# A change to a kernel

A Trainium2 kernel in Tile. Each change is traced through the code before it is run; then its result is given, and at the end why.

## The inputs

From the reference program:

~~~python
D_MODEL = 1024
BATCH = 1
SEQ = 512
DEPTH = 2
N_MIXERS = 4
EXPAND = 2
D_INNER = EXPAND * D_MODEL
EPS = 1e-6
SSD_HEAD_DIM = 64
SSD_HEADS = D_INNER // SSD_HEAD_DIM
SSD_GROUPS = 8
SSD_HPG = SSD_HEADS // SSD_GROUPS
SSD_STATE = 128
SSD_CONV = 5
SSD_CHUNK = 128
SSD_CONV_DIM = D_INNER + 2 * SSD_GROUPS * SSD_STATE
SSD_PROJ = D_INNER + SSD_CONV_DIM + 2 * SSD_HEADS
GLA_HEADS = 4
GLA_DK = D_MODEL // 2 // GLA_HEADS
GLA_DV = D_INNER // GLA_HEADS
GLA_RANK = 16
GLA_NORMALIZER = 16.0
GLA_CHUNK = 64
GLA_QK = GLA_HEADS * GLA_DK
GLA_PROJ = 2 * GLA_QK + 2 * D_INNER + 2 * GLA_RANK
HY_ORDER = 2
HY_SHORT = 3
HY_EMB = 33
HY_BANDS = (HY_EMB - 1) // 2
HY_FFN = 64
HY_INNER = 2
HY_FAST_PCT = 0.3
HY_SLOW_PCT = 1.5
HY_TARGET = 1e-2
HY_PROJ = (HY_ORDER + 2) * D_INNER
HY_FILT = 2 * HY_ORDER * D_INNER
ML_HEADS = 4
ML_DH = D_INNER // ML_HEADS
ML_DK = ML_DH // 2
ML_CONV = 5
ML_CHUNK = 64
ML_PROJ = 3 * D_INNER + 4 * ML_HEADS
DEPTH_2 = 1
CONV_CH = D_MODEL // 2
def setup_inputs(seed=0):
    out = dict(first_inputs(seed))
    for name, value in second_inputs(seed + 1).items():
        if name != "x":
            out[name + "_2"] = value
    return out
def setup_inputs(seed=0):
    import zlib
    import numpy as np
    out = dict(_drawn_inputs(seed))
    spreads = {}
    factors = {'ssd_d': 5.594,
     'ssd_gnorm': 3.005,
     'gla_norm': 3.199,
     'gla_b_gate': 8.0,
     'gla_onorm': 6.421,
     'norm_mix_g_2': 6.617,
     'conv_b_2': 4.364,
     'conv_ln_g_2': 7.59,
     'conv_ln_b_2': 8.0,
     'q_norm_g_2': 8.0,
     'kv_norm_g_2': 8.0,
     'norm_xattn_g_2': 8.0,
     'norm_mem_g_2': 8.0,
     'norm_mlp_g_2': 10.12,
     'final_norm_g_2': 7.969}
    for name, (base, spread) in spreads.items():
        noise = np.random.default_rng([zlib.crc32(name.encode()), seed]).standard_normal(out[name].shape)
        drawn = base * np.exp(spread * noise) if base else spread * noise
        out[name] = jnp.asarray(drawn.astype(out[name].dtype))
    for name, factor in factors.items():
        out[name] = (out[name] * factor).astype(out[name].dtype)
    return out
~~~

## The kernel

This version passes the check below. Parts that the changes do not touch are left out, as marked.

~~~python
import math
import numpy as np
from contextlib import ExitStack, contextmanager
import concourse.bass as bass
import concourse.tile as tile
from concourse import mybir
from concourse.masks import make_identity
from concourse._compat import with_exitstack
F32 = mybir.dt.float32
F32R = mybir.dt.float32r
I32 = mybir.dt.int32
U32 = mybir.dt.uint32
AF = mybir.ActivationFunctionType
ALU = mybir.AluOpType
PSUM = bass.MemoryType.PSUM
DRAM = bass.MemoryType.DRAM
P = 128
S = 512
NT = 4
D = 1024
KD = 8
EPS = 1e-6
BIG = 1.0e30
EARLY = 60
WSP = 4
PMM = 3
class Cols:
    def __init__(self, kb, items):
        self.kb = kb
        self.at = {}
        rows = 0
        for name, ap, n in items:
            self.at[name] = rows
            rows += n
        nt = (rows + P - 1) // P
        self.cols = kb.const.tile([P, nt * P], F32, name="cols")
        self.todo = [[] for _ in range(nt)]
        for name, ap, n in items:
            r = self.at[name]
            d = 0
            while d < n:
                t, o = divmod(r + d, P)
                m = min(n - d, P - o)
                self.todo[t].append((o, m, ap[d : d + m]))
                d += m
    def load(self, tiles=None):
        nc, kb = self.kb.nc, self.kb
        for t, parts in enumerate(self.todo):
            if tiles is not None and t not in tiles:
                continue
            raw = kb.act.tile([P, P], F32, tag="colraw", name="colraw", bufs=2)
            used = max(o + m for o, m, _ in parts)
            for o, m, ap in parts:
                nc.scalar.dma_start(raw[o : o + m], ap)
            ps = kb.psc.tile([P, P], F32, tag="sc", name="colps")
            nc.tensor.transpose(ps[:, :used], raw[:used], kb.ident[:used, :used])
            nc.scalar.copy(self.cols[:, t * P : t * P + used], ps[:, :used])
    def __call__(self, name, i=0):
        c = self.at[name] + i
        return self.cols[:, c : c + 1]
class KB:
    def __init__(self, ctx, tc, I, out):
        self.tc, self.nc, self.I, self.out = tc, tc.nc, I, out
        nc = self.nc
        pool = lambda name, bufs, **k: ctx.enter_context(tc.tile_pool(name=name, bufs=bufs, **k))
        self.const = pool("const", 1)
        self.wraw = pool("wraw", 2)
        self.wsp = pool("wsp", WSP)
        self.act = pool("act", 1)
        self.pmm = pool("pmm", PMM, space=PSUM)
        self.psc = pool("psc", 8 - PMM, space=PSUM)
        self.dram = pool("dram", 1, space=DRAM)
        self.ident = self.const.tile([P, P], F32, name="ident")
        make_identity(nc, self.ident)
        self.ones = self.const.tile([P, P], F32, name="ones")
        nc.gpsimd.memset(self.ones, 1.0)
        self.mhalf = self.const.tile([P, 8], F32, name="mhalf")
        nc.gpsimd.memset(self.mhalf, -0.5)
        self.hT = self.const.tile([P, KD, S], F32, name="hT")
        self.uh = self.const.tile([P, KD, S], F32R, name="uh")
        self.ul = self.const.tile([P, KD, S], F32R, name="ul")
    def chunk_mask(self, pool):
        nc = self.nc
        m = pool.tile([P, S], F32, name="chmask")
        nc.gpsimd.memset(m, 1.0)
        nc.gpsimd.memset(m.rearrange("p (c l) -> p c l", l=P)[:, :, 0:1], 0.0)
        return m
    def early(self):
        return self.tc.high_priority(offset=EARLY)
    @contextmanager
    def later(self, n):
        self.tc.cur_priority += n
        yield
        self.tc.cur_priority -= n
    def load_w(self, src, k):
        raw = self.wraw.tile([P, 2048], F32, tag="w", name="wraw")
        n = src.shape[1]
        v = raw[:, : k * n].rearrange("p (k n) -> p k n", n=n)
        with self.early():
            self.nc.sync.dma_start(v, src.rearrange("(k p) n -> p k n", p=P))
        return v
    def split(self, v):
        nc = self.nc
        k, n = v.shape[1], v.shape[2]
        hi = self.wsp.tile([P, 1024], F32R, tag="wh", name="whi")[:, : k * n].rearrange("p (k n) -> p k n", n=n)
        lo = self.wsp.tile([P, 1024], F32R, tag="wl", name="wlo")[:, : k * n].rearrange("p (k n) -> p k n", n=n)
        with self.early():
            nc.scalar.copy(hi, v)
            nc.vector.tensor_tensor(out=lo, in0=v, in1=hi.bitcast(F32), op=ALU.subtract)
        return hi, lo
    def mm3(self, out, ah, al, bh, bl, start, stop):
        nc = self.nc
        nc.tensor.matmul(out, lhsT=ah, rhs=bh, start=start, stop=False)
        nc.tensor.matmul(out, lhsT=ah, rhs=bl, start=False, stop=False)
        nc.tensor.matmul(out, lhsT=al, rhs=bh, start=False, stop=stop)
    def chan(self, W, c0, m, emit, xh=None, xl=None, k=KD):
# ... lines 117 to 120 left out
        for i0 in range(0, m, per):
# ... lines 122 to 124 left out
            for j0 in range(0, g, step):
                gg = min(step, g - j0)
                hi, lo = self.split(raw[:, :, j0 * P : (j0 + gg) * P])
                for j in range(gg):
                    ps = self.pmm.tile([P, S], F32, tag="mm", name="mmps")
# ... lines 130 to 133 left out
    def tok(self, W, c0, emit, xh=None, xl=None, k=KD, width=256):
# ... lines 135 to 142 left out
        for t in range(nt):
            ps = self.pmm.tile([P, S], F32, tag="mm", name="mmps")
# ... lines 145 to 149 left out
    def hilo(self, hi, lo, src, scale):
        nc = self.nc
        nc.scalar.activation(hi, src, AF.Copy, scale=scale) if not isinstance(scale, float) or scale != 1.0 else nc.scalar.copy(hi, src)
        if isinstance(scale, float) and scale == 1.0:
            nc.vector.tensor_tensor(out=lo, in0=src, in1=hi.bitcast(F32), op=ALU.subtract)
        else:
            nc.vector.scalar_tensor_tensor(out=lo, in0=src, scalar=scale, in1=hi.bitcast(F32),
                                           op0=ALU.mult, op1=ALU.subtract)
    def sums(self, acc):
        nc = self.nc
        n = acc.shape[1] // P
        ps = self.psc.tile([P, NT, 2], F32, tag="sc", name="stps")
        for j in range(n):
            nc.tensor.matmul(ps[:, j, 0:1], lhsT=acc[:, j * P : (j + 1) * P], rhs=self.ones[:, 0:1], start=True, stop=True)
        return ps[:, :n, 0]
    def power(self, dst, src):
        self.nc.gpsimd.tensor_tensor(out=dst, in0=src, in1=self.mhalf[:, : src.shape[1]], op=ALU.pow)
    def rstd_from_sums(self, acc, width, name):
        nc = self.nc
        sm = self.sums(acc)
        n = sm.shape[1]
        ms = self.act.tile([P, n], F32, tag="ms", name="ms", bufs=2)
        nc.vector.tensor_scalar(out=ms, in0=sm, scalar1=1.0 / width, scalar2=EPS, op0=ALU.mult, op1=ALU.add)
        rs = self.const.tile([P, n], F32, name=name)
        self.power(rs, ms)
        return rs
    def row_bcast(self, rs, dst):
        nc = self.nc
        n = rs.shape[1]
        ps = self.psc.tile([P, S], F32, tag="sc", name="rbps")
        for j in range(n):
            nc.tensor.matmul(ps[:, j * P : (j + 1) * P], lhsT=rs[:, j : j + 1].to_broadcast([P, P]), rhs=self.ident,
                             start=True, stop=True)
        nc.scalar.copy(dst, ps[:, : n * P])
    def squares(self, src, acc, first, scale=1.0):
        nc = self.nc
        if first:
            nc.scalar.activation(acc, src, AF.Square, scale=scale)
        else:
            sq = self.act.tile([P, S], F32, tag="sq", name="sq")
            nc.scalar.activation(sq, src, AF.Square, scale=scale)
            nc.vector.tensor_tensor(out=acc, in0=acc, in1=sq, op=ALU.add)
    def norm(self, gname, name):
        acc = self.act.tile([P, S], F32, tag="nacc", name="nacc", bufs=2)
        for k in range(KD):
            self.squares(self.hT[:, k, :], acc, k == 0)
            self.hilo(self.uh[:, k, :], self.ul[:, k, :], self.hT[:, k, :], self.cols(gname, k))
        rs = self.rstd_from_sums(acc, D, name)
        R = self.const.tile([P, S], F32, tag="R", name="R")
        self.row_bcast(rs, R)
        rh = self.const.tile([P, NT], F32, name=name + "h")
        self.nc.vector.tensor_scalar(out=rh, in0=rs, scalar1=0.5, scalar2=None, op0=ALU.mult)
        return rs, rh, R
    def load_x(self, x, gname):
        nc = self.nc
        xr = x.rearrange("(t p) d -> t p d", p=P)
        st = self.const.tile([P, 3, NT], F32, name="xstat")
        xt, xs = [], []
        for t in range(NT):
            a = self.wsp.tile([P, D], F32, tag="wh", name="xt")
            nc.sync.dma_start(a, xr[t])
            xt.append(a)
        for t in range(NT):
            b = self.wsp.tile([P, D], F32, tag="wl", name="xs")
            nc.scalar.activation(b, xt[t], AF.Square, accum_out=st[:, 0, t : t + 1])
            nc.vector.tensor_scalar(out=st[:, 1, t : t + 1], in0=st[:, 0, t : t + 1], scalar1=1.0 / D, scalar2=EPS,
                                    op0=ALU.mult, op1=ALU.add)
            nc.gpsimd.tensor_tensor(out=st[:, 2, t : t + 1], in0=st[:, 1, t : t + 1], in1=self.mhalf[:, 0:1], op=ALU.pow)
            nc.vector.tensor_scalar(out=b, in0=xt[t], scalar1=st[:, 2, t : t + 1], scalar2=None, op0=ALU.mult)
            xs.append(b)
        for k in range(KD):
            ps = self.psc.tile([P, S], F32, tag="sc", name="xps")
            for t in range(NT):
                nc.tensor.transpose(ps[:, t * P : (t + 1) * P], xs[t][:, k * P : (k + 1) * P], self.ident)
            self.hilo(self.uh[:, k, :], self.ul[:, k, :], ps, self.cols(gname, k))
        for k in range(KD):
            ps = self.psc.tile([P, S], F32, tag="sc", name="xps")
            for t in range(NT):
                nc.tensor.transpose(ps[:, t * P : (t + 1) * P], xt[t][:, k * P : (k + 1) * P], self.ident)
            nc.scalar.copy(self.hT[:, k, :], ps)
    def out_proj(self, W, r0, parts):
        nc = self.nc
        ks = [(h, l, i) for h, l in parts for i in range(h.shape[1])]
        k = len(ks)
        per = 2048 // (k * P)
        for i0 in range(0, KD, per):
            raw = self.load_w(W[r0 : r0 + k * P, i0 * P : (i0 + per) * P], k)
            step = 1024 // (k * P)
            for j0 in range(0, per, step):
                hi, lo = self.split(raw[:, :, j0 * P : (j0 + step) * P])
                for j in range(step):
                    m = i0 + j0 + j
                    ps = self.pmm.tile([P, S], F32, tag="mm", name="ops")
                    for kk, (yh, yl, i) in enumerate(ks):
                        self.mm3(ps, hi[:, kk, j * P : (j + 1) * P], lo[:, kk, j * P : (j + 1) * P],
                                 yh[:, i, :], yl[:, i, :], kk == 0, kk == k - 1)
                    nc.vector.tensor_tensor(out=self.hT[:, m, :], in0=ps, in1=self.hT[:, m, :], op=ALU.add)
class SSD:
    G = 8
    def __init__(self, kb):
        self.kb = kb
        self.nc = kb.nc
        I = kb.I
        self.W = I["ssd_w_in"][0]
        self.Wo = I["ssd_w_out"][0]
    def prepare(self, ctx):
        kb, nc = self.kb, self.nc
        pool = lambda name, bufs, **k: ctx.enter_context(kb.tc.tile_pool(name=name, bufs=bufs, **k))
        self.p1 = pool("ssd1", 1)
        self.p2 = pool("ssd2", 2)
        c = self.p1
        self.chmask = kb.chunk_mask(c)
        n = 160 + 32
        self.cw = c.tile([P, n], F32, name="cw")
        a = kb.cols.at["ssd_conv_w"]
        nc.vector.tensor_scalar(out=self.cw, in0=kb.cols.cols[:, a : a + n], scalar1=0.5, scalar2=None, op0=ALU.mult)
    def steps(self):
        kb, nc, I = self.kb, self.nc, self.kb.I
        c = self.p1
        hb = c.tile([64, 2], F32, name="hb")
        nc.scalar.dma_start(hb[:, 0:1], I["ssd_dt_bias"][0].rearrange("d h -> (d h)").unsqueeze(1))
        nc.scalar.dma_start(hb[:, 1:2], I["ssd_a_log"][0].rearrange("d h -> (d h)").unsqueeze(1))
        self.dbc = c.tile([P, 32], F32, name="dbc")
        nc.scalar.dma_start(self.dbc, I["ssd_d"][0].partition_broadcast(P))
        raw = kb.wraw.tile([P, KD, 64], F32, tag="w", name="dtraw")
        nc.sync.dma_start(raw, self.W[:, 6144:6208].rearrange("(k p) n -> p k n", p=P))
        hi, lo = kb.split(raw)
        ps = kb.pmm.tile([64, S], F32, tag="mm", name="dtps")
# ... lines 278 to 280 left out
        t = lambda nm: c.tile([64, S], F32, tag=tg.get(nm, "e0"), name=nm, bufs=1 if nm in tg else 5)
# ... lines 282 to 296 left out
        ea = c.tile([64, 1], F32, name="ea")
# ... lines 298 to 300 left out
        tot = c.tile([64, NT], F32, name="tot")
# ... lines 302 to 306 left out
        self.cumd = kb.dram.tile([64, S], F32, name="cumd")
# ... lines 308 to 313 left out
        et = c.tile([64, NT], F32, name="et")
# ... lines 315 to 319 left out
        for nm, src in (("nlb", tb), ("ec", ta), ("wt", wt)):
            ps = kb.psc.tile([P, NT, 64], F32, tag="sc", name="dtt")
            for j in range(NT):
                nc.tensor.transpose(ps[:, j, :], src[:, j * P : (j + 1) * P], kb.ident[:64, :64])
            o = c.tile([P, NT, 64], F32, name=nm)
# ... lines 325 to 327 left out
        dg = c.tile([64, NT, 64], F32, name="dg")
        nc.vector.tensor_tensor(out=dg, in0=et.unsqueeze(2).to_broadcast([64, NT, 64]),
                                in1=kb.ident[:64, :64].unsqueeze(1).to_broadcast([64, NT, 64]), op=ALU.mult)
        ps = kb.psc.tile([P, NT, 64], F32, tag="sc", name="etps")
        nc.tensor.matmul(ps, lhsT=kb.ones[:64], rhs=dg, start=True, stop=True)
        self.et = c.tile([P, NT, 64], F32, name="etb")
        nc.vector.tensor_copy(self.et, ps)
    def conv(self, ct, ps, acc):
        kb, nc = self.kb, self.nc
        w = lambda j: self.cw[:, j * 32 + ct : j * 32 + ct + 1]
        xp = self.p2.tile([P, S + 4], F32, tag="xp", name="xp")
# ... lines 339 to 347 left out
    def project_xbc(self, g):
        kb, nc = self.kb, self.nc
        outs = {}
        def xbc(key, ct):
            def f(i, ps):
                o = self.p2.tile([P, S], F32, tag=f"xc{key}{i}", name=f"xc{key}", bufs=1 if key == "x" else 2)
                self.conv(ct + i, ps, o)
                outs[key, i] = o
            return f
# ... lines 357 to 360 left out
    def transposes(self, st):
        kb, nc = self.kb, self.nc
        xt = st["xt"] = self.p2.tile([P, NT, 256], F32, tag="xtok", name="xtok")
        bt = st["bt"] = self.p2.tile([P, NT, P], F32, tag="btok", name="btok", bufs=1)
        for src, dst in ((st["B"], bt), (st["x"][0], xt[:, :, 0:P]), (st["x"][1], xt[:, :, P:])):
            ps = kb.psc.tile([P, NT, P], F32, tag="sc", name="xtp")
            for t in range(NT):
                nc.tensor.transpose(ps[:, t, :], src[:, t * P : (t + 1) * P], kb.ident)
            nc.scalar.copy(dst, ps)
    def project_z(self, st):
        kb, nc = self.kb, self.nc
        zs = st["zs"] = self.p2.tile([P, NT, 256], F32, tag="zs", name="zs")
        def z(t, ps):
            th = self.p2.tile([P, 256], F32, tag="zth", name="zth")
            nc.scalar.activation(th, ps, AF.Tanh, scale=0.5)
            nc.vector.scalar_tensor_tensor(out=zs[:, t, :], in0=th, scalar=1.0, in1=ps, op0=ALU.add, op1=ALU.mult)
        kb.tok(self.W, 256 * st["g"], z)
    def decays(self, st):
# ... lines 379 to 381 left out
        for h in range(4):
            es = []
            for d in range(2):
                row = 32 * d + h0 + h
                e = self.p1.tile([P, NT, P], F32, tag=f"e{d}", name="e", bufs=5 if d == 0 else 2)
# ... lines 387 to 395 left out
    def scan_a(self, st):
        kb, nc = self.kb, self.nc
        g, xt, bt, B, C = (st[k] for k in ("g", "xt", "bt", "B", "C"))
        h0 = 4 * g
        h4 = lambda a: a.rearrange("p (h d) -> p h d", d=64)
        cb = kb.psc.tile([P, NT, P], F32, tag="sc", name="cbps")
        for c in range(NT):
            nc.tensor.matmul(cb[:, c, :], lhsT=B[:, c * P : (c + 1) * P], rhs=C[:, c * P : (c + 1) * P], start=True, stop=True)
        cbs = self.p1.tile([P, NT, P], F32, tag="cbs", name="cbs")
        nc.scalar.copy(cbs, cb)
        sa = st["sa"] = self.p1.tile([P, NT, S], F32, tag="sa", name="sa")
        def delta(c, d0, d1):
            xw = self.p2.tile([P, 2, 4, 64], F32, tag="ti", name="xw")
            nd = d1 - d0
            wv = self.wt.rearrange("p c (d h) -> p c d h", d=2)[:, c, d0:d1, h0 : h0 + 4]
            nc.vector.tensor_tensor(out=xw[:, d0:d1], in0=h4(xt[:, c, :]).unsqueeze(1).to_broadcast([P, nd, 4, 64]),
                                    in1=wv.unsqueeze(3).to_broadcast([P, nd, 4, 64]), op=ALU.mult)
            ps = kb.psc.tile([P, 2, 256], F32, tag="sc", name="dsps")
            nc.tensor.matmul(ps[:, d0:d1, :], lhsT=bt[:, c, :], rhs=xw[:, d0:d1], start=True, stop=True)
            return ps
        def carry(dst, src, d, c, ps):
            e = self.et[:, c, 32 * d + h0 : 32 * d + h0 + 4].unsqueeze(2).to_broadcast([P, 4, 64])
            nc.vector.tensor_tensor(out=h4(dst), in0=h4(src), in1=e, op=ALU.mult)
            nc.vector.tensor_tensor(out=dst, in0=ps, in1=dst, op=ALU.add)
        L = lambda c: sa[:, c, 0:256]
# ... lines 421 to 433 left out
    def scan_b(self, st):
        kb, nc = self.kb, self.nc
        g, xt, C, sa, zs, ms = (st[k] for k in ("g", "xt", "C", "sa", "zs", "m"))
        h0 = 4 * g
        h4 = lambda a: a.rearrange("p (h d) -> p h d", d=64)
        ss = self.p2.tile([P, NT], F32, tag="ss", name="ss")
        yg = zs
        for c in range(NT):
            xd = self.p2.tile([P, 256], F32, tag="xd", name="xdsk")
            nc.gpsimd.tensor_tensor(out=h4(xd), in0=h4(xt[:, c, :]),
                                    in1=self.dbc[:, h0 : h0 + 4].unsqueeze(2).to_broadcast([P, 4, 64]), op=ALU.mult)
            d0, d1 = (1 if c == 0 else 0), (1 if c == NT - 1 else 2)
            cs = kb.psc.tile([P, 2, 256], F32, tag="sc", name="csps")
            nc.tensor.matmul(cs[:, d0:d1, :], lhsT=C[:, c * P : (c + 1) * P],
                             rhs=sa[:, c, :].rearrange("p (d n) -> p d n", d=2)[:, d0:d1, :], start=True, stop=True)
            ti = self.p2.tile([P, 2, 256], F32, tag="ti", name="ti")
            nd = d1 - d0
            ev = self.ec.rearrange("p c (d h) -> p c d h", d=2)[:, c, d0:d1, h0 : h0 + 4]
            nc.vector.tensor_tensor(out=ti.rearrange("p d (h e) -> p d h e", e=64)[:, d0:d1],
                                    in0=cs.rearrange("p d (h e) -> p d h e", e=64)[:, d0:d1],
                                    in1=ev.unsqueeze(3).to_broadcast([P, nd, 4, 64]), op=ALU.mult)
            for d in range(d0, d1):
                nc.gpsimd.tensor_tensor(out=xd, in0=xd, in1=ti[:, d, :], op=ALU.add)
            yp = kb.psc.tile([P, 256], F32, tag="sc", name="yps")
            for h in range(4):
                nc.tensor.matmul(yp[:, h * 64 : (h + 1) * 64], lhsT=ms[h][:, c, :], rhs=xt[:, c, h * 64 : (h + 1) * 64],
                                 start=True, stop=True)
            y = yg[:, c, :]
            nc.vector.tensor_tensor(out=xd, in0=yp, in1=xd, op=ALU.add)
            nc.vector.scalar_tensor_tensor(out=y, in0=xd, scalar=0.5, in1=zs[:, c, :], op0=ALU.mult, op1=ALU.mult)
            nc.scalar.activation(ti[:, 0, :], y, AF.Square, accum_out=ss[:, c : c + 1])
        rv = self.p2.tile([P, NT], F32, tag="rv", name="rv")
        nc.vector.tensor_scalar(out=rv, in0=ss, scalar1=1.0 / 256, scalar2=EPS, op0=ALU.mult, op1=ALU.add)
        nc.gpsimd.tensor_tensor(out=rv, in0=rv, in1=kb.mhalf[:, :NT], op=ALU.pow)
        for c in range(NT):
            nc.scalar.activation(yg[:, c, :], yg[:, c, :], AF.Copy, scale=rv[:, c : c + 1])
        yh = self.p2.tile([P, 2, S], F32R, tag="yh", name="yh", bufs=3)
        yl = self.p2.tile([P, 2, S], F32R, tag="yl", name="yl", bufs=3)
        for i in range(2):
            ps = kb.psc.tile([P, S], F32, tag="sc", name="ytp")
            for c in range(NT):
                nc.tensor.transpose(ps[:, c * P : (c + 1) * P], yg[:, c, i * P : (i + 1) * P], kb.ident)
            kb.hilo(yh[:, i, :], yl[:, i, :], ps, kb.cols("ssd_gnorm", 2 * g + i))
        return yh, yl
    def run(self):
        kb = self.kb
        with ExitStack() as ctx:
            self.prepare(ctx)
            done = []
# ... lines 483 to 495 left out
class GLA:
    def __init__(self, kb):
        self.kb = kb
        self.nc = kb.nc
        self.W = kb.I["gla_w_in"][0]
        self.Wo = kb.I["gla_w_out"][0]
    def prepare(self, ctx):
        kb, nc, I = self.kb, self.nc, self.kb.I
        pool = lambda name, bufs, **k: ctx.enter_context(kb.tc.tile_pool(name=name, bufs=bufs, **k))
        self.p1 = pool("gla1", 1)
        self.p2 = pool("gla2", 2)
        c = self.p1
        self.chmask = kb.chunk_mask(c)
        self.wg = c.tile([32, 2, S], F32, name="wg")
# ... lines 510 to 512 left out
        self.w2 = c.tile([P, P], F32, name="w2")
        nc.vector.tensor_scalar(out=self.w2, in0=kb.ident, scalar1=1.0, scalar2=None, op0=ALU.add)
        self.low = c.tile([P, NT, P], F32, name="low")
# ... lines 516 to 519 left out
        raw = kb.wraw.tile([P, KD, 32], F32, tag="w", name="glraw")
        nc.sync.dma_start(raw, self.W[:, 5120:5152].rearrange("(k p) n -> p k n", p=P))
        hi, lo = kb.split(raw)
        ps = kb.pmm.tile([32, S], F32, tag="mm", name="glps")
        for k in range(KD):
            kb.mm3(ps, hi[:, k, :], lo[:, k, :], kb.uh[:, k, :], kb.ul[:, k, :], k == 0, k == KD - 1)
        self.gl = c.tile([32, S], F32, name="gl")
        nc.vector.tensor_tensor(out=self.gl, in0=ps, in1=self.R[:32], op=ALU.mult)
    def gates(self, h):
# ... lines 529 to 531 left out
        for d in range(2):
            b = kb.cols("gla_b_gate", 4 * d + h)
            ps = kb.psc.tile([P, S], F32, tag="sc", name="lgps")
            nc.tensor.matmul(ps, lhsT=self.wg[:, d, h * P : (h + 1) * P], rhs=self.gl, start=True, stop=True)
            e = self.p1.tile([P, S], F32, tag="lge", name="lge", bufs=1)
# ... lines 537 to 539 left out
            lg = self.p1.tile([P, S], F32, tag="lg", name="lg", bufs=1)
            nc.vector.tensor_scalar(out=lg, in0=ps, scalar1=b, scalar2=0.0, op0=ALU.add, op1=ALU.min)
            nc.vector.tensor_tensor(out=lg, in0=lg, in1=e, op=ALU.subtract)
            cm = self.p1.tile([P, S], F32, tag=f"cm{d}", name="cm")
            nc.vector.tensor_tensor_scan(out=cm, data0=self.chmask, data1=lg, initial=0.0, op0=ALU.mult, op1=ALU.add)
            sm = self.p2.tile([P, 3, NT], F32, tag=f"sm{d}", name="sm")
# ... lines 546 to 559 left out
    def project(self, h):
        kb, nc = self.kb, self.nc
        q = self.p1.tile([P, S], F32, tag="q", name="q")
        k = self.p1.tile([P, S], F32, tag="k", name="k")
        def ev(dst, sc):
            return lambda i, ps: nc.vector.scalar_tensor_tensor(out=dst, in0=ps, scalar=sc, in1=self.R, op0=ALU.mult, op1=ALU.mult)
# ... lines 566 to 569 left out
        for d in range(2):
            for src, sc, dst, nm in ((q, 1.0 / 16, qg, "qg"), (k, -1.0 / 16, kg, "kg")):
                t = self.p1.tile([P, S], F32, tag=f"{nm}{d}", name=nm)
# ... lines 573 to 576 left out
        for d in range(2):
            ps = kb.psc.tile([P, NT, P], F32, tag="sc", name="ktp")
# ... lines 579 to 581 left out
            t = self.p1.tile([P, NT, P], F32, tag=f"kt{d}", name="kt")
            nc.scalar.copy(t[:, cs[0] : cs[-1] + 1, :], ps[:, cs[0] : cs[-1] + 1, :])
            kt.append(t)
        v = self.p2.tile([P, NT, S], F32, tag="v", name="v")
        for j in range(2):
            def vf(t, ps, j=j):
                nc.scalar.activation(v[:, t, 256 * j : 256 * (j + 1)], ps, AF.Copy, scale=self.rs[:, t : t + 1])
            kb.tok(self.W, 1024 + 512 * h + 256 * j, vf)
        return dict(h=h, qg=qg, kg=kg, kt=kt, v=v, ws=ws)
    def project_z(self, st):
        kb, nc = self.kb, self.nc
        h = st["h"]
        zs = self.p1.tile([P, NT, S], F32, tag="zs", name="zs")
        for j in range(2):
            def zf(t, ps, j=j):
                th = self.p2.tile([P, 256], F32, tag="zth", name="zth")
                nc.scalar.activation(th, ps, AF.Tanh, scale=self.rh[:, t : t + 1])
                nc.vector.scalar_tensor_tensor(out=zs[:, t, 256 * j : 256 * (j + 1)], in0=th, scalar=1.0, in1=ps,
                                               op0=ALU.add, op1=ALU.mult)
            kb.tok(self.W, 3072 + 512 * h + 256 * j, zf)
        st["zs"] = zs
    def scan_a(self, st):
# ... lines 604 to 606 left out
        for d in range(2):
            ps = kb.psc.tile([P, NT, P], F32, tag="sc", name="atp")
# ... lines 609 to 612 left out
        att = self.p1.tile([P, NT, P], F32, tag="att", name="att")
        nc.vector.tensor_tensor(out=att, in0=aps[0], in1=self.w2.unsqueeze(1).to_broadcast([P, NT, P]), op=ALU.mult)
        nc.vector.copy_predicated(out=att, mask=self.low.bitcast(U32), data=aps[1])
        T = [{}, {}]
        for i in range(3):
            for d in range(2):
                c, n = (i, i + 1) if d == 0 else (3 - i, 2 - i)
                ps = kb.psc.tile([P, S], F32, tag="sc", name="dsp")
                nc.tensor.matmul(ps, lhsT=kt[d][:, c, :], rhs=v[:, c, :], start=True, stop=True)
                t = self.p1.tile([P, S], F32, tag=f"T{d}{n}", name="T")
# ... lines 623 to 630 left out
    def scan_b(self, st):
        kb, nc = self.kb, self.nc
        qg, v, zs, att, T = (st[n] for n in ("qg", "v", "zs", "att", "T"))
        yg = self.p1.tile([P, NT, S], F32, tag="yg", name="yg")
        for c in range(NT):
            cs = slice(c * P, (c + 1) * P)
            ps = kb.psc.tile([P, S], F32, tag="sc", name="op")
            ms = [(att[:, c, :], v[:, c, :])]
            ms += [(qg[d][:, cs], T[d][c]) for d in range(2) if c in T[d]]
            for i, (a, b) in enumerate(ms):
                nc.tensor.matmul(ps, lhsT=a, rhs=b, start=i == 0, stop=i == len(ms) - 1)
            ss = self.p2.tile([P, 2], F32, tag="ss", name="ss")
            sq = self.p1.tile([P, S], F32, tag="lge", name="sqo", bufs=1)
            nc.scalar.activation(sq, ps, AF.Square, accum_out=ss[:, 0:1])
            nc.vector.tensor_scalar(out=ss[:, 0:1], in0=ss[:, 0:1], scalar1=1.0 / 512, scalar2=EPS, op0=ALU.mult, op1=ALU.add)
            nc.gpsimd.tensor_tensor(out=ss[:, 1:2], in0=ss[:, 0:1], in1=kb.mhalf[:, 0:1], op=ALU.pow)
            nc.vector.tensor_tensor(out=ss[:, 0:1], in0=ss[:, 1:2], in1=self.rh[:, c : c + 1], op=ALU.mult)
            nc.vector.scalar_tensor_tensor(out=yg[:, c, :], in0=ps, scalar=ss[:, 0:1], in1=zs[:, c, :],
                                           op0=ALU.mult, op1=ALU.mult)
        outs = []
        for i2 in range(2):
            yh = self.p2.tile([P, 2, S], F32R, tag="yh", name="yh", bufs=2)
            yl = self.p2.tile([P, 2, S], F32R, tag="yl", name="yl", bufs=2)
            for i in range(2):
                ps = kb.psc.tile([P, S], F32, tag="sc", name="ytp")
                j = 2 * i2 + i
                for c in range(NT):
                    nc.tensor.transpose(ps[:, c * P : (c + 1) * P], yg[:, c, j * P : (j + 1) * P], kb.ident)
                kb.hilo(yh[:, i, :], yl[:, i, :], ps, kb.cols("gla_onorm", j))
            outs.append((yh, yl))
        return outs
    def run(self):
        kb = self.kb
        with ExitStack() as ctx:
            self.prepare(ctx)
            parts = None
            for h in range(4):
                st = self.project(h)
                self.scan_a(st)
                self.project_z(st)
                if parts is not None:
                    kb.out_proj(self.Wo, (h - 1) * 512, parts)
                parts = self.scan_b(st)
            kb.out_proj(self.Wo, 3 * 512, parts)
NEG = -3.0e38
NG1 = 6
def rope_tables(kb):
    nc, I = kb.nc, kb.I
    with kb.tc.tile_pool(name="rope", bufs=1) as pool:
        half = 16
        inv = np.power(np.float32(10000.0), -(np.arange(half, dtype=np.float32) / np.float32(half))).astype(np.float32)
        shp = [P, NT, half]
        pos = pool.tile([P, NT], I32, name="pos")
        nc.scalar.dma_start(pos, I["positions_2"][0].rearrange("(t p) -> p t", p=P))
        pf = pool.tile([P, NT], F32, name="posf")
        nc.vector.tensor_copy(pf, pos)
        T = lambda nm: pool.tile(shp, F32, name=nm)
        fr, ang, n, nh, nl, r, t = T("rfr"), T("rang"), T("rn"), T("rnh"), T("rnl"), T("rr"), T("rt")
        for j in range(half):
            nc.gpsimd.memset(fr[:, :, j : j + 1], float(inv[j]))
        nc.vector.tensor_tensor(out=ang, in0=fr, in1=pf.unsqueeze(2).to_broadcast(shp), op=ALU.mult)
        magic = 12582912.0
        nc.vector.tensor_scalar(out=n, in0=ang, scalar1=float(np.float32(1 / (2 * math.pi))), scalar2=magic, op0=ALU.mult, op1=ALU.add)
        nc.vector.tensor_scalar(out=n, in0=n, scalar1=-magic, scalar2=None, op0=ALU.add)
        nc.vector.tensor_scalar(out=nh, in0=n, scalar1=magic * 4096, scalar2=None, op0=ALU.add)
        nc.vector.tensor_scalar(out=nh, in0=nh, scalar1=-magic * 4096, scalar2=None, op0=ALU.add)
        nc.vector.tensor_tensor(out=nl, in0=n, in1=nh, op=ALU.subtract)
        rest = 2 * math.pi
        parts = []
        for e in (9, 20, 31):
            q = math.floor(rest * 2.0 ** e) / 2.0 ** e
            parts.append(q)
            rest -= q
        parts.append(rest)
        nc.vector.tensor_copy(r, ang)
        for q in parts:
            for m in (nh, nl):
                nc.vector.tensor_scalar(out=t, in0=m, scalar1=float(np.float32(-q)), scalar2=None, op0=ALU.mult)
                nc.vector.tensor_tensor(out=r, in0=r, in1=t, op=ALU.add)
        lim = float(np.nextafter(np.float32(math.pi), np.float32(0)))
        kb.sin = kb.const.tile(shp, F32, name="rsin")
        kb.cos = kb.const.tile(shp, F32, name="rcos")
        nc.vector.tensor_scalar(out=t, in0=r, scalar1=lim, scalar2=-lim, op0=ALU.min, op1=ALU.max)
        nc.scalar.activation(kb.sin, t, AF.Sin)
        nc.vector.tensor_scalar(out=nl, in0=t, scalar1=-1.0, scalar2=None, op0=ALU.mult)
        nc.vector.tensor_tensor(out=t, in0=t, in1=nl, op=ALU.max)
        nc.vector.tensor_scalar(out=t, in0=t, scalar1=-1.0, scalar2=math.pi / 2, op0=ALU.mult, op1=ALU.add)
        nc.scalar.activation(kb.cos, t, AF.Sin)
class Block:
    def __init__(self, kb):
        self.kb = kb
        self.nc = kb.nc
        self.W = kb.I["w_in_2"][0]
    def prepare(self, ctx):
        kb, nc, I = self.kb, self.nc, self.kb.I
        pool = lambda name, bufs, **k: ctx.enter_context(kb.tc.tile_pool(name=name, bufs=bufs, **k))
        self.pool = pool
        self.p1 = pool("blkP", 1)
        self.cb = self.p1.tile([P, P], F32, name="cbias")
        nc.gpsimd.memset(self.cb, 0.0)
        nc.gpsimd.affine_select(out=self.cb, in_=self.cb, pattern=[[-1, P]], compare_op=ALU.is_ge, fill=NEG,
                                base=0, channel_multiplier=1)
    def enter(self):
        kb, nc = self.kb, self.nc
        acc = [kb.act.tile([P, S], F32, tag="nacc", name="nacc", bufs=2) for _ in range(2)]
# ... lines 736 to 740 left out
        st = kb.const.tile([P, 4, NT], F32, name="enst")
# ... lines 742 to 749 left out
        self.R = kb.const.tile([P, S], F32, tag="R", name="R")
        kb.row_bcast(r2, self.R)
        R1 = kb.act.tile([P, S], F32, tag="nacc", name="R1", bufs=2)
        kb.row_bcast(r1, R1)
        with kb.later(400):
            for k in range(KD):
                nc.vector.scalar_tensor_tensor(out=kb.hT[:, k, :], in0=kb.hT[:, k, :], scalar=kb.cols("final_norm", k),
                                               in1=R1, op0=ALU.mult, op1=ALU.mult)
    def memory(self):
        kb, nc, I = self.kb, self.nc, self.kb.I
        ss = self.pb.tile([P, 4], F32, name="mss")
        mh = self.pb.tile([P, KD, 256], F32R, tag="cl", name="mh")
        ml = self.pb.tile([P, KD, 256], F32R, tag="ch", name="ml")
        mt = []
        for t in range(2):
            m = kb.wraw.tile([P, D], F32, tag="w", name="memt")
            nc.sync.dma_start(m, I["mem_2"][0, t * P : (t + 1) * P, :])
            sq = self.pb.tile([P, D], F32, tag="msq", name="msq")
# ... lines 768 to 773 left out
        for k in range(KD):
            ps = kb.psc.tile([P, 256], F32, tag="sc", name="mtp")
# ... lines 776 to 778 left out
        self.xk = self.pb.tile([P, 4, 256], F32, name="xk")
        self.xv = self.pb.tile([P, 2, S], F32, name="xv")
        W = I["w_xkv_2"][0]
# ... lines 782 to 785 left out
    def conv_in(self, j):
        kb, nc, W = self.kb, self.nc, self.W
        z = self.p1.tile([P, 30 + S], F32, tag="zp", name="zp", bufs=2)
        def fa(i, ps):
            nc.gpsimd.memset(z[:, 0:30], 0.0)
            nc.vector.tensor_tensor(out=z[:, 30:], in0=ps, in1=self.R, op=ALU.mult)
        def fg(i, ps):
            g = self.p1.tile([P, S], F32, tag="cg", name="cg", bufs=2)
            nc.vector.tensor_tensor(out=g, in0=ps, in1=self.R, op=ALU.mult)
            nc.scalar.activation(g, g, AF.Tanh, scale=0.5)
            nc.vector.scalar_tensor_tensor(out=z[:, 30:], in0=g, scalar=1.0, in1=z[:, 30:], op0=ALU.add, op1=ALU.mult)
            self.conv_tile(j, z)
        kb.chan(W, 128 * j, 1, fa)
        kb.chan(W, 512 + 128 * j, 1, fg)
    def project(self):
        kb, nc, I, W = self.kb, self.nc, self.kb.I, self.W
        self.cq = self.pa.tile([P, 3, S], F32, tag="kt", name="cq")
        self.ckv = self.pa.tile([P, 2, S], F32, tag="T0", name="ckv")
        def lat(dst):
            return lambda i, ps: nc.vector.tensor_tensor(out=dst[:, i, :], in0=ps, in1=self.R, op=ALU.mult)
        kb.chan(W, 1024, 3, lat(self.cq))
        kb.chan(W, 1408, 2, lat(self.ckv))
        raw = kb.wraw.tile([P, KD, 32], F32, tag="w", name="krraw")
        nc.sync.dma_start(raw, W[:, 1664:1696].rearrange("(k p) n -> p k n", p=P))
        hi, lo = kb.split(raw)
        ps = kb.pmm.tile([32, S], F32, tag="mm", name="krps")
        for k in range(KD):
            kb.mm3(ps, hi[:, k, :], lo[:, k, :], kb.uh[:, k, :], kb.ul[:, k, :], k == 0, k == KD - 1)
        self.kr = self.pa.tile([32, S], F32, tag="PT", name="kr", bufs=2)
        nc.vector.tensor_tensor(out=self.kr, in0=ps, in1=self.R[:32], op=ALU.mult)
    def gates(self, i0, n):
        kb, nc = self.kb, self.nc
        def f(i, ps):
            if i0 + i < NG1:
                g = self.p1.tile([P, S], F32, tag="gt", name="gt", bufs=NG1)
            else:
                g = self.pb.tile([P, S], F32, tag="gt", name="gt", bufs=16 - NG1)
            nc.vector.tensor_tensor(out=g, in0=ps, in1=self.R, op=ALU.mult)
            nc.scalar.activation(g, g, AF.Tanh, scale=0.5)
            self.gt[i0 + i] = g
        kb.chan(self.W, 1696 + P * i0, n, f)
    def conv_tile(self, j, z):
        kb, nc = self.kb, self.nc
        if j == 0:
            a = kb.cols.at["conv_w_2"]
            self.cw = self.p1.tile([P, 124], F32, name="cw2")
            nc.vector.tensor_scalar(out=self.cw, in0=kb.cols.cols[:, a : a + 124], scalar1=0.5, scalar2=None, op0=ALU.mult)
            self.ca = self.p1.tile([P, 4, S], F32, tag="bigA", name="cacc")
# ... lines 834 to 836 left out
        for i in range(30):
          with kb.later(1500):
            nc.vector.scalar_tensor_tensor(out=acc, in0=z[:, i : i + S], scalar=w(i), in1=acc, op0=ALU.mult, op1=ALU.add)
    def conv_norm(self):
        kb, nc = self.kb, self.nc
        sm = self.p1.tile([P, S], F32, tag="zp", name="csum", bufs=2)
# ... lines 843 to 845 left out
        ps = kb.psc.tile([P, S], F32, tag="sc", name="cmps")
        nc.tensor.matmul(ps, lhsT=kb.ones, rhs=sm, start=True, stop=True)
        acc = kb.act.tile([P, S], F32, tag="nacc", name="nacc", bufs=2)
# ... lines 849 to 853 left out
        R = self.p1.tile([P, S], F32, tag="cg", name="Rln", bufs=2)
        kb.row_bcast(rs, R)
        gb = self.p1.tile([P, 8], F32, name="lngb")
# ... lines 857 to 859 left out
        self.ch = self.pb.tile([P, 4, S], F32R, tag="ch", name="ch")
        self.cl = self.pb.tile([P, 4, S], F32R, tag="cl", name="cl")
        for j in range(4):
            c = self.ca[:, j, :]
            nc.vector.tensor_tensor(out=c, in0=c, in1=R, op=ALU.mult)
            th = self.p1.tile([P, S], F32, tag="zp", name="lnth", bufs=2)
# ... lines 866 to 869 left out
    def latents(self):
        kb, nc, I = self.kb, self.nc, self.kb.I
        def prep(src, n, gname, name):
            acc = kb.act.tile([P, S], F32, tag="nacc", name="nacc", bufs=2)
            h = self.p1.tile([P, 3, S], F32R, tag="oh", name="lath")
            l = self.p1.tile([P, 3, S], F32R, tag="ol", name="latl")
            for i in range(n):
                kb.squares(src[:, i, :], acc, i == 0)
                kb.hilo(h[:, i, :], l[:, i, :], src[:, i, :], kb.cols(gname, i))
            return h, l, kb.rstd_from_sums(acc, 128 * n, name)
        self.qt = self.pa.tile([P, NT, 8, 96], F32, tag="qt", name="qt")
        h, l, rq = prep(self.cq, 3, "q_norm", "rs_q")
        rqs = self.p1.tile([P, NT], F32, name="rqs")
# ... lines 883 to 885 left out
            def f(t, ps, j=j):
                nc.scalar.activation(qf[:, t, 256 * j : 256 * (j + 1)], ps, AF.Copy, scale=rqs[:, t : t + 1])
            kb.tok(I["w_uq_2"][0], 256 * j, f, xh=h, xl=l, k=3)
        h, l, rk = prep(self.ckv, 2, "kv_norm", "rs_kv")
        self.kt = self.pa.tile([P, NT, 8, 96], F32, tag="kt", name="kt")
        self.vt = self.pa.tile([P, NT, 8, 64], F32, tag="vt", name="vt")
        for j in range(4):
            def f(t, ps, j=j):
                pv = ps.rearrange("p (h d) -> p h d", d=128)
                nc.scalar.activation(self.kt[:, t, 2 * j : 2 * j + 2, 0:64], pv[:, :, 0:64], AF.Copy, scale=rk[:, t : t + 1])
                nc.scalar.activation(self.vt[:, t, 2 * j : 2 * j + 2, :], pv[:, :, 64:128], AF.Copy, scale=rk[:, t : t + 1])
            kb.tok(I["w_ukv_2"][0], 256 * j, f, xh=h, xl=l, k=2)
        ps = kb.psc.tile([P, NT, 32], F32, tag="sc", name="krtp")
        for t in range(NT):
            nc.tensor.transpose(ps[:, t, :], self.kr[:, t * P : (t + 1) * P], kb.ident[:32, :32])
        krt = self.pa.tile([P, NT, 32], F32, name="krt")
        nc.vector.tensor_copy(krt, ps)
        kro = self.pa.tile([P, NT, 32], F32, name="kro")
        tm = self.pa.tile([P, NT, 16], F32, name="krtm")
# ... lines 905 to 917 left out
        w = [self.pa.tile(shp, F32, tag=f"T{i}", name="rw") for i in range(3)]
# ... lines 919 to 925 left out
    def softmax(self, ps, n, dst):
        nc = self.nc
        mx = self.p1.tile([P, 3], F32, tag="smx", name="smx", bufs=4)
        nc.vector.tensor_reduce(out=mx[:, 0:1], in_=ps, axis=mybir.AxisListType.X, op=ALU.max, negate=True)
        nc.scalar.activation(dst, ps, AF.Exp, bias=mx[:, 0:1], accum_out=mx[:, 1:2])
        nc.vector.reciprocal(mx[:, 2:3], mx[:, 1:2])
        nc.vector.tensor_scalar(out=dst, in0=dst, scalar1=mx[:, 2:3], scalar2=None, op0=ALU.mult)
    def attend(self):
        kb, nc = self.kb, self.nc
        self.oh = self.p1.tile([P, 4, S], F32R, tag="oh", name="oh")
        self.ol = self.p1.tile([P, 4, S], F32R, tag="ol", name="ol")
        for hp in range(4):
            op = kb.psc.tile([P, S], F32, tag="sc", name="ops")
            for hh in range(2):
                h = 2 * hp + hh
                T = []
                for src, nm in ((self.qt, "qT"), (self.kt, "kT")):
                    ps = kb.psc.tile([96, S], F32, tag="sc", name="qtp")
                    for t in range(NT):
                        nc.tensor.transpose(ps[:, t * P : (t + 1) * P], src[:, t, h, :], kb.ident)
                    d = self.pa.tile([96, S], F32, tag=f"T{2 * (h % 2) + len(T)}", name=nm)
# ... lines 947 to 949 left out
                for i in range(NT):
                    n = (i + 1) * P
                    ps = kb.psc.tile([P, S], F32, tag="sc", name="scp")
                    nc.tensor.matmul(ps[:, :n], lhsT=T[0][:, i * P : (i + 1) * P], rhs=T[1][:, :n], start=True, stop=True)
                    nc.vector.tensor_tensor(out=ps[:, i * P : n], in0=ps[:, i * P : n], in1=self.cb, op=ALU.add)
                    pb = self.pa.tile([P, n], F32, tag=f"P{i}", name="P")
                    self.softmax(ps[:, :n], n, pb)
                    pbs.append(pb)
                for j in range(NT):
                    ps = kb.psc.tile([P, S], F32, tag="sc", name="ptp")
                    for i in range(j, NT):
                        nc.tensor.transpose(ps[:, i * P : (i + 1) * P], pbs[i][:, j * P : (j + 1) * P], kb.ident)
                    pt = self.pa.tile([P, S], F32, tag="PT", name="PT", bufs=2)
# ... lines 963 to 967 left out
        kb, nc, I = self.kb, self.nc, self.kb.I
        mh, ml = kb.uh, kb.ul
        def fc(i, ps):
            g = self.gt[i]
            nc.vector.scalar_tensor_tensor(out=g, in0=g, scalar=1.0, in1=ps, op0=ALU.add, op1=ALU.mult)
        def fm(i, ps):
            g = self.gt[8 + i]
            nc.vector.scalar_tensor_tensor(out=g, in0=g, scalar=1.0, in1=ps, op0=ALU.add, op1=ALU.mult)
            nc.gpsimd.tensor_tensor(out=g, in0=g, in1=self.gt[i], op=ALU.add)
            kb.hilo(mh[:, i, :], ml[:, i, :], g, 0.5)
# ... lines 978 to 980 left out
    def cross(self):
        kb, nc, I = self.kb, self.nc, self.kb.I
        _, _, R = kb.norm("norm_xattn", "rs_x")
        xq = self.pb.tile([P, 4, S], F32, tag="ch", name="xq")
        kb.chan(I["w_xq_2"][0], 0, 4, lambda i, ps: nc.vector.scalar_tensor_tensor(
            out=xq[:, i, :], in0=ps, scalar=128.0 ** -0.5, in1=R, op0=ALU.mult, op1=ALU.mult))
        oh = self.p1.tile([P, 4, S], F32R, tag="oh", name="xoh")
        ol = self.p1.tile([P, 4, S], F32R, tag="ol", name="xol")
        for h in range(4):
            pt = [kb.psc.tile([P, S], F32, tag="sc", name="xptp") for _ in range(2)]
            for i in range(NT):
                ps = kb.psc.tile([P, 256], F32, tag="sc", name="xsp")
                nc.tensor.matmul(ps, lhsT=xq[:, h, i * P : (i + 1) * P], rhs=self.xk[:, h, :], start=True, stop=True)
                pb = self.pb.tile([P, 256], F32, tag="xP", name="xP", bufs=2)
# ... lines 995 to 997 left out
            op = kb.pmm.tile([P, S], F32, tag="mm", name="xop")
            for j in range(2):
                ptS = self.pb.tile([P, S], F32, tag="gt", name="xPT", bufs=16 - NG1)
# ... lines 1001 to 1004 left out
    def mlp(self):
        kb, nc, I = self.kb, self.nc, self.kb.I
        rs, _, _ = kb.norm("norm_mlp", "rs_m")
        r2 = self.pc.tile([P, NT], F32, name="r2")
        nc.vector.tensor_tensor(out=r2, in0=rs, in1=rs, op=ALU.mult)
        ht = self.pc.tile([P, NT, D], F32, name="ht")
        fg = self.pc.tile([P, D], F32, name="fg")
        nc.scalar.dma_start(fg, I["final_norm_g_2"].partition_broadcast(P))
        for t in range(NT):
            for q in range(2):
                ps = kb.psc.tile([P, S], F32, tag="sc", name="htp")
# ... lines 1016 to 1019 left out
        def up(q):
            fh = self.pc.tile([P, KD, S], F32R, tag="fh", name="ffh", bufs=2)
            fl = self.pc.tile([P, KD, S], F32R, tag="fl", name="ffl", bufs=2)
            def f(i, ps):
                r = self.pc.tile([P, S], F32, tag="rl", name="rl", bufs=2)
                nc.scalar.activation(r, ps, AF.Relu)
                nc.vector.tensor_tensor(out=r, in0=r, in1=r, op=ALU.mult)
                kb.hilo(fh[:, i, :], fl[:, i, :], r, 1.0)
            kb.chan(W1, 1024 * q, KD, f)
            return fh, fl
        def down(q, ff):
            for n in range(4):
                def f(t, ps, n=n):
                    o = ht[:, t, 256 * n : 256 * (n + 1)]
                    nc.vector.scalar_tensor_tensor(out=o, in0=ps, scalar=r2[:, t : t + 1], in1=o, op0=ALU.mult, op1=ALU.add)
                    if q == 3 and n == 3:
                        self.finish(t, ht, fg)
                kb.tok(W2[1024 * q : 1024 * (q + 1), :], 256 * n, f, xh=ff[0], xl=ff[1])
# ... lines 1038 to 1044 left out
    def finish(self, t, ht, fg):
        kb, nc = self.kb, self.nc
        ss = self.pc.tile([P, 2], F32, tag="fss", name="fss", bufs=2)
        sq = self.pc.tile([P, D], F32, tag="rl", name="fsq", bufs=2)
        nc.scalar.activation(sq, ht[:, t, :], AF.Square, accum_out=ss[:, 0:1])
        nc.vector.tensor_scalar(out=ss[:, 0:1], in0=ss[:, 0:1], scalar1=1.0 / D, scalar2=EPS, op0=ALU.mult, op1=ALU.add)
        nc.gpsimd.tensor_tensor(out=ss[:, 1:2], in0=ss[:, 0:1], in1=kb.mhalf[:, 0:1], op=ALU.pow)
        nc.vector.scalar_tensor_tensor(out=ht[:, t, :], in0=ht[:, t, :], scalar=ss[:, 1:2], in1=fg, op0=ALU.mult, op1=ALU.mult)
        nc.sync.dma_start(kb.out[t * P : (t + 1) * P, :], ht[:, t, :])
    def run(self):
        kb = self.kb
        with ExitStack() as ctx:
            self.prepare(ctx)
            self.gt = {}
            with ExitStack() as cx:
                self.pa = cx.enter_context(kb.tc.tile_pool(name="blkA", bufs=1))
# ... lines 1061 to 1067 left out
                self.conv_in(3)
                self.gates(0, NG1)
            self.pb = ctx.enter_context(kb.tc.tile_pool(name="blkB", bufs=1))
            self.gates(NG1, 16 - NG1)
            self.memory()
            self.conv_norm()
            self.merge()
            self.cross()
        with ExitStack() as ctx:
            self.pc = ctx.enter_context(kb.tc.tile_pool(name="blkC", bufs=1))
            self.mlp()
def rows(ap):
    return ap.rearrange("(t p) -> t p", p=P)
@with_exitstack
def kernel_body(ctx: ExitStack, tc: tile.TileContext, I: dict, out: bass.AP):
# ... lines 1083 to 1108 left out
    kb.gg = kb.const.tile([P, KD], F32, name="gg")
# ... lines 1110 to 1114 left out
_INS = ["x", "ssd_norm", "ssd_w_in", "ssd_conv_w", "ssd_conv_b", "ssd_dt_bias", "ssd_a_log", "ssd_d", "ssd_gnorm",
# ... lines 1116 to 1119 left out
def kernel(**inputs):
    import concourse.bacc as _bacc
    from concourse.bass_utils import run_bass_kernel_spmd as _run
    nc = _bacc.Bacc("TRN2", target_bir_lowering=False, num_devices=1)
    arrays, aps = {}, {}
    for name in _INS:
        a = np.ascontiguousarray(inputs[name])
        arrays[f"in_{name}_dram"] = a
        aps[name] = nc.dram_tensor(f"in_{name}_dram", a.shape, mybir.dt.from_np(a.dtype), kind="ExternalInput").ap()
    out = nc.dram_tensor("out_0_dram", (S, D), F32, kind="ExternalOutput").ap()
    with tile.TileContext(nc, schedule_with_timeline_sim=True) as tc:
        kernel_body(tc, aps, out)
    r = _run(nc, [arrays], core_ids=[0])
    return r.results[0]["out_0_dram"].reshape(1, S, D)
~~~

## The check

Each version is built for the chip and then run in the instruction-level simulator with its race detector on. The run must end, and the outputs must be finite and agree with the reference within bounds. A version can fail by a data race, a semaphore race, a deadlock, NaN or inf, wrong values, a read of memory that it has not written, or a refusal by the build. The simulator fills memory that was never written with NaN and refuses most reads of bytes that still belong to an earlier tile. Tile gives a tile its slot at its first write; tiles of one tag take their slots in the order in which the code first writes them, while other ready work may be reordered; a deadlock over slots is found when the kernel is built. The race detector takes semaphore waits and drains, with what follows from them, as order. Queue order serves between TensorE's matmuls and transposes, except in the row-tile case below; on another engine it does not order a compute instruction's write after an earlier compute instruction's read, whatever the distance. It also counts as data races, when nothing orders them, two engines on one PSUM bank and 32-partition quadrant, reads included; two matmuls from different row tiles of one tiling mode into one bank and quadrant; and two Pool instructions in which different Q7 cores both read or both write the same 16 partitions, the cores being counted from each operand's start partition. A wait on an engine's compute instruction covers its earlier compute instructions. Most reads of SBUF or PSUM bytes last written under another tensor's name are refused, padding included.

## Change 1, to the kernel above

~~~diff
--- before.py
+++ after.py
@@ -22,7 +22,7 @@
 EPS = 1e-6
 BIG = 1.0e30
 EARLY = 60
-WSP = 4
+WSP = 3
 PMM = 3
 class Cols:
     def __init__(self, kb, items):
@@ -201,16 +201,19 @@
         self.nc.vector.tensor_scalar(out=rh, in0=rs, scalar1=0.5, scalar2=None, op0=ALU.mult)
         return rs, rh, R
     def load_x(self, x, gname):
+        with self.tc.tile_pool(name="xin", bufs=1) as pool:
+            self._load_x(x, gname, pool)
+    def _load_x(self, x, gname, pool):
         nc = self.nc
         xr = x.rearrange("(t p) d -> t p d", p=P)
         st = self.const.tile([P, 3, NT], F32, name="xstat")
         xt, xs = [], []
         for t in range(NT):
-            a = self.wsp.tile([P, D], F32, tag="wh", name="xt")
+            a = pool.tile([P, D], F32, name=f"xt{t}")
             nc.sync.dma_start(a, xr[t])
             xt.append(a)
         for t in range(NT):
-            b = self.wsp.tile([P, D], F32, tag="wl", name="xs")
+            b = pool.tile([P, D], F32, name=f"xs{t}")
             nc.scalar.activation(b, xt[t], AF.Square, accum_out=st[:, 0, t : t + 1])
             nc.vector.tensor_scalar(out=st[:, 1, t : t + 1], in0=st[:, 0, t : t + 1], scalar1=1.0 / D, scalar2=EPS,
                                     op0=ALU.mult, op1=ALU.add)
@@ -673,7 +676,7 @@
                 parts = self.scan_b(st)
             kb.out_proj(self.Wo, 3 * 512, parts)
 NEG = -3.0e38
-NG1 = 6
+NG1 = 10
 def rope_tables(kb):
     nc, I = kb.nc, kb.I
     with kb.tc.tile_pool(name="rope", bufs=1) as pool:
~~~

### Trace

1. The hunks, in order.
 - `WSP = 4` becomes 3: tags `wh` and `wl` of pool `wsp`, 4 KiB per slot each.
 - `load_x` opens pool `xin` with bufs=1 and passes it to `_load_x`.
 - `xt` leaves tag `wh` for `name=f"xt{t}"`, and `xs` leaves tag `wl` for `name=f"xs{t}"`: eight [128, 1024] fp32 tiles.
 - `NG1 = 6` becomes 10: tag `gt` has 10 slots in `blkP` and 6 in `blkB`; the two `gates` calls and the `xPT` bufs follow.

2. Do the eight tiles share one slot in `xin`? All four `a` tiles stay live until the last transposes, so one slot would deadlock at t=1. They carry distinct names and no tag. In `rope_tables`, `T = lambda nm: pool.tile(shp, F32, name=nm)` builds seven tiles in a bufs=1 pool, all from one call site; `n`, `nh`, `nl`, `r` and `t` are live together. A slot taken from the variable or the call site would jam there, so the name makes the tag. xt0..xt3 and xs0..xs3 get eight slots.

3. Who writes each tile before its first read? t=0: the DMA fills `xt0` whole; ACT Square writes `xs0`, accumulating into `st[:, 0, 0:1]`; DVE writes `st[:, 1, 0:1]`; Pool writes `st[:, 2, 0:1]`; DVE overwrites `xs0` from `xt0`. t=3 is the same on `xt3`, `xs3` and column 3. The transposes read `xs[t][:, k*P:(k+1)*P]`, k=0..7, ending at column 1024. Every byte read was written under the same name. Operand types and engines are as before.

4. Can a later pool take `xin`'s bytes while PE still reads `xt`? The last readers are the k=7 transposes before `nc.scalar.copy(self.hT[:, 7, :], ps)`. Each tile has a release depending on all its accessors, and a tile at those addresses must wait for it. The `rope` pool closes in the same manner. No printed reader keeps `xt` or `xs` after the return.

5. Space during the load. `hT`, `uh` and `ul` take 16 KiB each, `wraw` 16, `wsp` 24 and `xin` 32: 120 KiB, plus the remaining const and act tiles, of which those printed are at most 4 KiB apiece, except `cols`, whose width is left out. The Trainium skill's SBUF page gives about 208 KiB usable. The call site is in the lines left out, so a complete sum cannot be formed. The SSD pools open only in `run` through `prepare`, and on the printed lines nothing shows them open here.

6. Do three `wh`/`wl` slots suffice? `split` makes one of each, up to 1024 elements. In `out_proj` with k=4, per=4 and step=2: each split serves two m tiles, then dies; one is live and two are spare. `chan` splits in its inner loop and uses the pair at once. `tok` has lines left out: k=8 and width 256 give 2048 elements, hence two splits, both needed through `for t in range(nt)`. Two live of three leaves one for prefetch. The next `tok` needs two: its first takes the spare, its second waits for the previous call's last matmuls, which do not depend on it. No cycle appears. k=3 gives 768 elements and k=2 gives 512, one split each. The only printed users needing four slots were `xt` and `xs`, now moved.

7. Space in the block. With `blkA` open: `gt` in `blkP` goes from 6*2 = 12 KiB to 20 KiB, +8192 bytes; `wsp` loses one `wh` and one `wl` slot, -8192 bytes. The net is 0, so that peak is unchanged. With `blkB`: +8 in `blkP`, -8 in `blkB`, -8 in `wsp`, net -8 KiB. SSD, GLA and `blkC` each gain 8 KiB of room.

8. Gate indices. `gates(0, 10)`: i=0 is gt[0] at column 1696; i=5 is column 2336; i=9 is column 2848, with 9 < 10, so `blkP`, tenth slot of ten. `gates(10, 6)` starts at 1696 + 1280 = 2976; i=5 is gt[15] at 3616, ending at 3744; six tiles in six `blkB` slots. Counts 10 and 6 stay even, matching a 2048-element load of two column tiles at k=8. `fm` reads gt[8+i]: gt[8] and gt[9] are now in `blkP`, still open.

9. Can `xPT` starve on six slots? Four heads times two are eight tiles. Their predecessors are gt[10..15], last needed in `merge`, which precedes `cross`. xPT 6 waits for xPT 0, used by head 0's matmul. With at most two per head, the ring moves on.

10. Weighing. The riskiest access is the four long-lived `xt` tiles in a bufs=1 pool, closed by distinct names as in `T = lambda nm: ...`. The three-slot ring is closed by the 2048/1024 count, although part of `tok` is unseen. The block's growth is cancelled exactly. No fault is found; a pass is forecast, with the residue on the unseen call site and `tok`.

Verdict before the run: it passes the check (chance of passing: 88 in 100).

### Result

The version passed the check.

## Why change 1 passed

A near version deadlocked:

~~~text
DeadlockException: Deadlock detected!
Tile xp_450 (needed by I-451, InstMemset from kernel.py::339) is waiting for a slot of tag 'xp' (without tag= or offset=, a tile's tag is its name) of pool 'ssd2' (bufs=2); all of that tag's slots are held by xp_364, xp_407.
Tile xt_101 (needed by I-102, InstDMACopy from kernel.py::210) is waiting for a slot of tag 'wh' of pool 'wsp' (bufs=3); all of that tag's slots are held by xt_95, xt_97, xt_99.
Tile wraw_418 (needed by I-419, InstDMACopy from kernel.py::100) is waiting for a slot of tag 'w' of pool 'wraw' (bufs=2); all of that tag's slots are held by wraw_332, wraw_375.
[cut]
~~~

From that version to this one:

~~~diff
--- before.py
+++ after.py
@@ -202,4 +202,7 @@
         return rs, rh, R
     def load_x(self, x, gname):
+        with self.tc.tile_pool(name="xin", bufs=1) as pool:
+            self._load_x(x, gname, pool)
+    def _load_x(self, x, gname, pool):
         nc = self.nc
         xr = x.rearrange("(t p) d -> t p d", p=P)
@@ -207,9 +210,9 @@
         xt, xs = [], []
         for t in range(NT):
-            a = self.wsp.tile([P, D], F32, tag="wh", name="xt")
+            a = pool.tile([P, D], F32, name=f"xt{t}")
             nc.sync.dma_start(a, xr[t])
             xt.append(a)
         for t in range(NT):
-            b = self.wsp.tile([P, D], F32, tag="wl", name="xs")
+            b = pool.tile([P, D], F32, name=f"xs{t}")
             nc.scalar.activation(b, xt[t], AF.Square, accum_out=st[:, 0, t : t + 1])
             nc.vector.tensor_scalar(out=st[:, 1, t : t + 1], in0=st[:, 0, t : t + 1], scalar1=1.0 / D, scalar2=EPS,
~~~

Lowering `WSP` to 3 is safe only because `load_x` no longer draws on the `wsp` rings. All four `xt` tiles are live together: the second transpose loop reads `xt[t][:, k * P : (k + 1) * P]` for every t at every k up to 7. The four `xs` tiles are also live together through the first transpose loop.

The near version kept `tag="wh"` with three slots. Its message shows the fourth tile, `xt_101`, waiting while `xt_95`, `xt_97` and `xt_99` hold all three. None can be released, because their last readers come after transposes that need the fourth tile. The waits of `wraw_418` and `xp_450` are likely consequences, since `split` needs slots of tag `wh` and the projections need `uh` and `ul` from `load_x`.

The passing version writes `name=f"xt{t}"` and `name=f"xs{t}"` in pool `xin`. The message states the deciding rule: without `tag=` or `offset=`, a tile's tag is its name. Eight names therefore give eight slots even at bufs=1. A single fixed name there would leave one slot for four live tiles (not run).

The remaining printed `wsp` users go through `split`, up to 1024 elements per tile. The `gt` tag keeps 16 slots in all, 10 in `blkP` and 6 in `blkB`, and the 8192 bytes added to `blkP` equal those freed by `wsp`.

On a chip. No chip run of this version is shown, and a pass in the simulator leaves that open.

The trace in hindsight. The forecast was right. Steps 2 and 6 decided it: step 2 found distinct tags by name for the long-lived tiles, and step 6 named `xt` and `xs` as the only printed users needing four slots. One detail of step 2 is false: in `rope_tables`, `n` is last read when `nl` is computed, before `r` and `t` are first written, so the five are not all live together. `n`, `nh` and `nl` are, and so are `nh`, `nl`, `r` and `t`, so its conclusion stands.

Step 2 inferred the naming rule from `rope_tables`; the near version's message states it outright. Step 5 rested on the omitted call site and could form no full sum; the pass settles that the space fits. Step 6 took the two splits of `tok` from sizes, as part of `tok` is left out; the pass settles that three slots cause no deadlock. Step 9 relied on parts of `merge` and `cross` that are not printed.

To carry over. When a tag's slot count is lowered, count for every user of that tag how many tiles are live at once, including borrowers such as an input load. If those tiles move to a bufs=1 pool, check that each simultaneously live tile has its own tag (its name, where no `tag=` is given), or that `bufs=` on the tile gives their shared tag enough slots, as for `gt`.
